# A change to a kernel

A Trainium2 kernel in raw Bass. Each change is traced through the code before it is run; then its result is given, and at the end why.

## The inputs

From the reference program:

~~~python
D_MODEL = 1024
BATCH = 1
SEQ = 512
DEPTH = 2
GRID_W = 64
CTX_LEN = 256
CONV_DIM = 512
CONV_K = 31
ML_HEADS = 4
ML_HEAD_DIM = 128
ML_DIM = ML_HEADS * ML_HEAD_DIM
ML_CHUNK = 128
MLA_HEADS = 8
QK_NOPE = 64
QK_ROPE = 32
V_HEAD = 64
Q_LORA = 768
KV_LORA = 256
ROPE_THETA = 10000.0
ROPE_FREQ = QK_ROPE // 4
MLA_SCALE = (QK_NOPE + QK_ROPE) ** -0.5
Q_BLOCK = 128
D_FF = 4 * D_MODEL
N_BRANCH = 3
LN_EPS = 1e-5
COLS = (2 * CONV_DIM, 3 * ML_DIM, ML_DIM, 4 * ML_HEADS, Q_LORA, KV_LORA, QK_ROPE, N_BRANCH * D_MODEL)
IN_SPLITS = tuple(int(s) for s in np.cumsum(COLS)[:-1])
N_IN = int(sum(COLS))
OFF_GIF = COLS[0] + COLS[1] + COLS[2]
DEPTH_2 = 1
PLE_DIM = 256
D_MIX = D_MODEL
W_GRP = D_MIX // 4
N_HEADS_GRP = 4
HEAD_DIM = W_GRP // N_HEADS_GRP
GMLP_CHUNK = 128
RGLRU_CONV = 4
RGLRU_C = 8.0
HGRN_CHUNK = 64
POOL_WINDOWS = (2, 4, 8, 16)
D_FF_2 = 2816
FFN_CONV = 3
EPS = 1e-6
COLS_A = 2 * W_GRP
COLS_B = 2 * W_GRP
COLS_C = 4 * W_GRP
COLS_D = W_GRP
OFF_B = COLS_A
def setup_inputs(seed=0):
    out = dict(first_inputs(seed))
    for name, value in second_inputs(seed + 1).items():
        if name != "x":
            out[name + "_2"] = value
    return out
def setup_inputs(seed=0):
    import zlib
    import numpy as np
    out = dict(_drawn_inputs(seed))
    spreads = {}
    factors = {'ctx': 6.951,
     'c_ctx': 6.052,
     'b_mod': 5.621,
     'b_dw': 8.0,
     'conv_norm_g': 8.0,
     'conv_norm_b': 8.0,
     'mlstm_norm_g': 8.0,
     'q_norm_g': 8.0,
     'w_uq': 8.0,
     'kv_norm_g': 8.0,
     'w_ukv': 3.712,
     'w_mla_out': 3.668,
     'b_out': 8.0,
     'b1': 8.0,
     'b2': 8.0,
     'norm1_g_2': 3.866,
     'a_ln_g_2': 128.163,
     'a_ln_b_2': 125.559,
     'b_ba_2': 154.335,
     'b_bx_2': 58.915,
     'c_norm_g_2': 86.627,
     'norm2_g_2': 13.272,
     'ffn_conv_b_2': 13.236,
     'norm3_g_2': 200.0,
     'final_g_2': 24.188,
     'a_bs_2': 17.13,
     'b_conv_b_2': 20.849,
     'd_scale_2': 13.355,
     'p_2': 8.0,
     'w_pe_2': 8.0,
     'w_pg_2': 8.0}
    for name, (base, spread) in spreads.items():
        noise = np.random.default_rng([zlib.crc32(name.encode()), seed]).standard_normal(out[name].shape)
        drawn = base * np.exp(spread * noise) if base else spread * noise
        out[name] = jnp.asarray(drawn.astype(out[name].dtype))
    for name, factor in factors.items():
        out[name] = (out[name] * factor).astype(out[name].dtype)
    return out
~~~

## The kernel

This version passes the check below. Parts that the changes do not touch are left out, as marked.

~~~python
from contextlib import ExitStack
import numpy as np
import concourse.bass as bass
from concourse import mybir
F32 = mybir.dt.float32
F32R = mybir.dt.float32r
I32 = mybir.dt.int32
ALU = mybir.AluOpType
ACT = mybir.ActivationFunctionType
AX = mybir.AxisListType
P = 128
D = 1024
KT = D // P
# ... lines 14 to 45 left out
        self.sem, self.before = sem, 0
    def at(self, k):
        return self.before + k
# ... lines 49 to 132 left out
        for name, src, at in tile:
# ... lines 134 to 152 left out
def plan_weights(core, a):
    runs, core.runs = [], {}
    def add(name, groups, loads, body=4, split=True, looped=True, kts=None):
        before = runs[-1] if runs else None
        run = Run(name, before.first + before.groups if runs else 0, groups, loads, body,
                  [split] * body if isinstance(split, bool) else split,
# ... lines 159 to 161 left out
        core.runs[name] = run
# ... lines 163 to 220 left out
    core.run_list = runs
    core.n_groups = runs[-1].first + runs[-1].groups
def load_weights(core, sp, upto):
    for run in core.run_list:
# ... lines 225 to 228 left out
        def load(i, q, n_of_i):
# ... lines 230 to 232 left out
            if not isinstance(n, int) or n >= SLOTS:
# ... lines 234 to 251 left out
    core.loaded = max(core.loaded, min(upto, core.n_groups))
# ... lines 253 to 263 left out
def high_part(core, act, run, i, q):
    slot = landed(core, act, run, i, q)
    order = [x for x in range(run.body) if run.split[x]]
    at = order.index(q) - LEAD
    if isinstance(i, int) and i == 0 and at < 0:
        split = [r.first + g for r in core.run_list for g in range(r.groups) if r.split[g % r.body]]
        at = split.index(run.first + q) - LEAD
# ... lines 271 to 276 left out
def low_part(core, pool, run, i, q):
# ... lines 278 to 280 left out
    pool.tensor_tensor(core.ring_low[:, split_slot(run, q), 0:n], core.ring[:, (run.first + q) % SLOTS, 0:n],
                                 high.bitcast(F32), ALU.subtract).then_inc(core.split_ready.sem, 1)
# ... lines 283 to 303 left out
def bodies(eng, n, before=0):
# ... lines 305 to 312 left out
    at = order.index(q) + LEAD
# ... lines 314 to 325 left out
def gemm(core, f, width=T):
    return bank(core, 2 * f, width)
def product(core, pe, run, i, q, use, f, high, low, kts=KT, width=T, first=True, last=True, m=P, ready=None, cuts=None, between=None, late=0, ks=None, done=True):
# ... lines 329 to 340 left out
        for a, b, at in cuts:
# ... lines 342 to 345 left out
        for a, b, at in cuts:
# ... lines 347 to 361 left out
def paired_products(core, pe, run, q, use, f, high, low, ready, width=T, cuts=None, between=None):
# ... lines 363 to 368 left out
        for a, b, at in cuts:
# ... lines 370 to 373 left out
        for a, b, at in cuts:
# ... lines 375 to 391 left out
        if between is not None and k in between:
# ... lines 393 to 397 left out
def first_products(core, pe, run):
# ... lines 399 to 409 left out
    for k in range(KT):
        if 0 < k < KT - 1:
            core.first.make_rows(pe, k + 1)
        pe.wait_ge(u.high_made.sem, u.high_made.at(k + 1))
# ... lines 414 to 447 left out
def view(core, at, n, width=T):
    return core.arena[:, at:at + n * width].rearrange("p (f t) -> p f t", t=width)
A_QT, A_KT, A_VA, A_SIGO = 0, 3072, 6144, 9240
# ... lines 451 to 468 left out
def col(core, name, k=0, n=1):
# ... lines 470 to 472 left out
        self.core, self.source = core, a["first_modulation"]
# ... lines 474 to 520 left out
    core.tokens_in = [core.flag(f"tokens_loaded{k}") for k in range(KT)]
    core.constants_in, core.vectors_in, cond_in = (core.flag(n + "_loaded") for n in ("constants", "vectors", "conditions"))
    core.cleared, cond_ready = core.flag("rows_cleared"), core.flag("conditions_ready")
# ... lines 524 to 587 left out
    for at in (8, 32):
# ... lines 589 to 593 left out
class Features:
    def __init__(self, core, high, low):
        self.core, self.high, self.low = core, high, low
        self.made, self.high_made, self.ready = core.flag("features_made"), core.flag("features_high_made"), core.flag("features_ready")
        self.pool_ready = core.flag("features_ready_from_pool")
    def split_high(self, act, raw, k, w):
        act.wait_ge(self.made.sem, self.made.at(k + 1))
        act.activation(self.high[:, k, 0:w], raw, ACT.Copy).then_inc(self.high_made.sem, 1)
    def split_low(self, eng, raw, k, w):
        eng.wait_ge(self.high_made.sem, self.high_made.at(k + 1))
        ready = self.pool_ready if eng is self.core.nc.gpsimd else self.ready
        eng.tensor_tensor(self.low[:, k, 0:w], raw, self.high[:, k, 0:w].bitcast(F32), ALU.subtract).then_inc(ready.sem, 1)
    def gain_high(self, act, x, gain, k, w):
        act.activation(self.high[:, k, 0:w], x, ACT.Copy, scale=gain).then_inc(self.high_made.sem, 1)
    def gain_low(self, dve, x, gain, k, w):
        dve.wait_ge(self.high_made.sem, self.high_made.at(k + 1))
        self.core.nc.vector.scalar_tensor_tensor(self.low[:, k, 0:w], x, gain, self.high[:, k, 0:w].bitcast(F32), ALU.mult,
                                                 ALU.subtract).then_inc(self.ready.sem, 1)
    def gain_passed(self, n):
        self.high_made.passed(n)
# ... lines 614 to 623 left out
    def passed(self, n, from_pool=0):
        self.made.passed(n)
        self.high_made.passed(n)
# ... lines 627 to 629 left out
class Modulated(Features):
    def modulate(self, l, shift, scale, w, tmp, act_tiles=ACT_TILES):
        mod = self.core.mod[l]
        self.w, self.tmp, self.act_tiles = w, tmp, act_tiles
# ... lines 634 to 636 left out
    def make_high(self, act, tiles=range(KT), free=None):
        for k in tiles:
# ... lines 639 to 643 left out
            ins.then_inc(self.high_made.sem, 1)
            if k in self.act_tiles:
                self.wait(act, k - 2)
                for j, a, b in self.spans:
                    ins = act.activation(self.tmp[:, k % 2, a:b], self.core.x[:, k, a:b], ACT.Identity, scale=self.scale(k, j),
                                         bias=self.shift(k, j))
                ins.then_inc(self.made_by_act.sem, 1)
    def make_low(self, dve, tiles=range(KT), free=None):
        for k in range(tiles[0], tiles[-1] + 2):
            if k in tiles and k not in self.act_tiles:
                if k >= 2:
                    self.wait(dve, k - 2)
                for j, a, b in self.spans:
                    ins = dve.tensor_scalar(self.tmp[:, k % 2, a:b], self.core.x[:, k, a:b], self.scale(k, j),
# ... lines 658 to 661 left out
    def make_low_in_turn(self, dve, k):
        if k >= 2:
            self.wait(dve, k - 2)
        for j, a, b in self.spans:
            ins = dve.tensor_scalar(self.tmp[:, k % 2, a:b], self.core.x[:, k, a:b], self.scale(k, j), self.shift(k, j), ALU.mult,
# ... lines 667 to 669 left out
    def low_part(self, dve, k, free=None):
# ... lines 671 to 675 left out
        dve.wait_ge(self.high_made.sem, self.high_made.at(k + 1))
        if free is not None:
            free(dve, k)
        dve.tensor_tensor(self.low[:, k, 0:self.w], self.tmp[:, k % 2, 0:self.w], self.high[:, k, 0:self.w].bitcast(F32),
                          ALU.subtract).then_inc(self.ready.sem, 1)
    def passed(self):
        self.made.passed(KT - len(self.act_tiles))
        self.made_by_act.passed(len(self.act_tiles))
        self.high_made.passed(KT)
# ... lines 685 to 704 left out
def project_stage(core, l, seam=None):
# ... lines 706 to 725 left out
    sig, tmp = view(core, A_SIGO, 2), view(core, A_SIGO + 2 * T, 2)
    squares, partial, rstd = view(core, A_QT, 4), view(core, A_KT, 2), view(core, A_KT, 4)
# ... lines 728 to 732 left out
    if seam is None:
        core.u.modulate(l, 0, 1, T, tmp, act_tiles=())
# ... lines 735 to 750 left out
    def _(pool):
# ... lines 752 to 761 left out
        for g in range(12):
            low_part(core, pool, *group("qkv", g))
            if g == gates_after + 1:
# ... lines 765 to 767 left out
                nc.gpsimd.tensor_tensor(logsig, below, logsig, ALU.subtract).then_inc(log_ready.sem, 1)
    @block.tensor
    def _(pe):
        high, low = core.u.operands()
        for n, (name, g) in enumerate(order):
# ... lines 773 to 786 left out
            if (name, g) == ("cq", 4):
# ... lines 788 to 790 left out
                spread_sums(core, pe, lambda j: gemm(core, 2), [(j, squares[:, j, 0:wx]) for j in range(4)], lambda j: True,
                            lambda j: j >= 2).then_inc(half_summed.sem, 1)
            elif name == "small":
                pe.wait_ge(squared.sem, squared.at(8))
                spread_sums(core, pe, lambda j: gemm(core, 2 + j // 2), [(j, squares[:, j, 0:(wx, T)[j // 2]]) for j in range(4)],
# ... lines 796 to 822 left out
    def _(act):
# ... lines 824 to 854 left out
        for n, (name, g) in enumerate(order):
# ... lines 856 to 884 left out
            elif name == "cq":
                if g >= 4:
                    act.wait_ge(half_summed.sem, half_summed.at(1))
                act.activation(squares[:, g % 4, 0:w], src, ACT.Square, bias=col(core, f"b_cq{l}", g)).then_inc(squared.sem, 1)
                act.activation(cq[:, g, 0:w], src, ACT.Identity, bias=col(core, f"b_cq{l}", g)).then_inc(free[f].sem, 1)
            elif name == "ckv":
                act.activation(squares[:, 2 + g, 0:w], src, ACT.Square, bias=col(core, f"b_ckv{l}", g)).then_inc(squared.sem, 1)
# ... lines 892 to 929 left out
    def _(dve):
# ... lines 931 to 970 left out
        def gate_rows():
# ... lines 972 to 993 left out
            for d in range(2):
                row(nc.vector.tensor_tensor(rows[rd[d], G, :], turned_rows[32 * d:32 * d + 4, :], rows[rd[d], B_, :], ALU.subtract))
# ... lines 996 to 1010 left out
            args(nc.vector.tensor_tensor(chunked(rows[both_rows, F_, :]), mrow[both_rows, 0:6].unsqueeze(2).to_broadcast([36, NT, P]),
                                         chunked(maximum[both_rows]), ALU.subtract))
            args(nc.vector.scalar_tensor_tensor(rows[both_rows, B_, :], rows[both_rows, B_, :], -1.0, maximum[both_rows], ALU.mult,
                                                ALU.subtract))
            for d in range(2):
                nc.vector.tensor_tensor(chunked(rows[rd[d], W_, :]), chunked(rows[rd[d], G, :]), ends[d].to_broadcast([4, NT, P]),
                                        ALU.subtract).then_inc(args_ready.sem, 1)
            for d in range(2):
                nc.vector.tensor_tensor(mrow[rd[d], 6:12], mrow[rd[d], 0:6], ends[d].rearrange("p c o -> p (c o)"),
                                        ALU.subtract).then_inc(args_ready.sem, 1)
# ... lines 1021 to 1070 left out
class SquareSum:
    def __init__(self, core, dve, tmp):
        self.nc, self.dve, self.tmp, self.total, self.step = core.nc, dve, tmp, core.square_sum, core.flag("square_step")
        self.nc.vector.memset(self.total, 0.0).then_inc(self.step.sem, 1)
    def add(self, x, n, before=0):
        self.dve.wait_ge(self.step.sem, self.step.at(2 * n + 1) + 2 * before)
        self.nc.vector.tensor_tensor(self.tmp, x, x, ALU.mult).then_inc(self.step.sem, 1)
        self.dve.wait_ge(self.step.sem, self.step.at(2 * n + 2) + 2 * before)
        self.nc.vector.tensor_tensor(self.total, self.total, self.tmp, ALU.add).then_inc(self.step.sem, 1)
class TokenScale:
    def __init__(self, core, rstd, half, squares, count=D, name="token"):
        self.core, self.rstd, self.half, self.squares, self.count = core, rstd, half, squares, count
        self.summed, self.logged, self.step = (core.flag(f"{name}_{n}") for n in ("summed", "logged", "step"))
    def sum(self, pe):
        total = self.core.flag("square_step")
        pe.wait_ge(total.sem, total.at(0))
        pe.matmul(self.squares, self.core.ones, self.core.square_sum, start=True, stop=True).then_inc(self.summed.sem, 1)
    def first_guess(self, act):
        act.wait_ge(self.summed.sem, self.summed.at(1))
        act.activation(self.rstd, self.squares, ACT.Ln, scale=1.0 / self.count, bias=self.core.eps[:, 1:2]).then_inc(self.logged.sem, 1)
        act.wait_ge(self.logged.sem, self.logged.at(1))
        act.activation(self.rstd, self.rstd, ACT.Exp, scale=-0.5).then_inc(self.step.sem, 1)
    def refine(self, dve):
        v, step = self.core.nc.vector, self.step
        dve.wait_ge(self.logged.sem, self.logged.at(1))
        v.tensor_scalar(self.half, self.squares, -0.5 / self.count, -0.5 * RMS_EPS, ALU.mult, ALU.add).then_inc(step.sem, 1)
# ... lines 1097 to 1108 left out
        self.core, self.kt, self.va, self.gates = core, view(core, A_KT, 4), va_view(core), Gates(core)
# ... lines 1110 to 1121 left out
        copied, at = (self.s["k_copied"], i) if i < self.early else (self.s["v_copied"], 4)
# ... lines 1123 to 1179 left out
def attention_stage(core, l):
# ... lines 1181 to 1189 left out
    at = NT * MLA_HEADS * VH
# ... lines 1191 to 1224 left out
    squares, partial, mean, half = keys_of[0:4], keys_of[0], keys_of[0], keys_of[1]
# ... lines 1226 to 1275 left out
    def _(pe):
# ... lines 1277 to 1312 left out
        conv_sums([squares[f][:, 0:wz] for f in range(4)])
# ... lines 1314 to 1505 left out
    def _(act):
# ... lines 1507 to 1545 left out
        for f in range(4):
            act.wait_ge(c["centered"].sem, c["centered"].at(f + 1))
            act.activation(squares[f][:, 0:wz], z[:, f, 0:wz], ACT.Square).then_inc(c["squared"].sem, 1)
# ... lines 1549 to 1652 left out
    def _(dve):
# ... lines 1654 to 1685 left out
        def query_low(p, j):
            dve.wait_ge(s["rounded"].sem, s["rounded"].at(4 * p + 2 * j + 1))
            nc.vector.tensor_tensor(low_queries[p][j][0:QH, 0:wq], queries[j][0:QH, p, 0:wq], round_queries[p][j][0:QH, 0:wq].bitcast(F32),
                                    ALU.subtract).then_inc(s["query_low"].sem, 1)
        def key_low(p, j):
            dve.wait_ge(s["rounded"].sem, s["rounded"].at(4 * p + 2 * j + 2))
            nc.vector.tensor_tensor(low_keys[p][j][0:QH, :], keys_of[2 * p + j][0:QH, :], round_keys[p][j][0:QH, :].bitcast(F32),
                                    ALU.subtract).then_inc(s["key_low"].sem, 1)
# ... lines 1694 to 1819 left out
    at = R_CQ
# ... lines 1821 to 1831 left out
    at = R_GIF - 2 * 532
# ... lines 1833 to 2069 left out
    core.head_norm = HeadNorm(core, l, s, hs, mean_var, shift, sigo, mla, mla_out, ntk, len(outs), n_steps, pool_steps[outs[-1]],
                              heads_of_act, lambda dve: moments(dve, stat_late), lambda dve: denominator(dve, n_steps - 1), divide_late)
class LateModulation:
    def __init__(self, core, l, a, heads_out):
        self.core, self.l, self.n = core, l, 2 if l == 0 else 1
# ... lines 2075 to 2138 left out
class HeadNorm:
    def __init__(self, core, l, s, hs, mean_var, shift, sigo, mla, mla_out, ntk, n_outs, n_steps, n_added, of_act, late_moments,
                 last_denominator, divide_late):
        self.core, self.l, self.s, self.hs, self.mean_var, self.shift, self.sigo = core, l, s, hs, mean_var, shift, sigo
# ... lines 2143 to 2188 left out
    def scale(self, dve):
# ... lines 2190 to 2196 left out
        for h in (0, 3):
            for c in range(self.ntk):
                z = self.hs[:, c, h, :]
                vector.tensor_scalar(z, z, v[:, c, h, 0:1], v[:, c, h, 1:2], ALU.subtract, ALU.mult).then_inc(s["scaled"].sem, 1)
# ... lines 2201 to 2229 left out
def merge_stage(core, l, late):
# ... lines 2231 to 2237 left out
    high_made, split_made = core.flag("branch_high_made"), core.flag("branch_split_made")
# ... lines 2239 to 2285 left out
    def _(act):
# ... lines 2287 to 2290 left out
        for b, run in enumerate(runs):
# ... lines 2292 to 2294 left out
            for k in range(4):
                if b == 0:
                    norm.free_branch(act, k)
                act.activation(core.y.high[:, k, 0:w], branches[b][:, k, 0:w], ACT.Copy).then_inc(high_made.sem, 1)
# ... lines 2299 to 2302 left out
            for i, last in bodies(act, 4, 1 if b == 0 else 0):
# ... lines 2304 to 2314 left out
                if b == 0 and isinstance(i, int) and i == 0:
# ... lines 2316 to 2329 left out
    def _(dve):
        def split_merged(k):
            dve.wait_ge(merged_high.sem, merged_high.at(k + 1))
            nc.vector.tensor_tensor(core.u.low[:, k, 0:w], merged[:, k, 0:w], core.u.high[:, k, 0:w].bitcast(F32),
                                    ALU.subtract).then_inc(merged_split.sem, 1)
# ... lines 2335 to 2340 left out
        for b, run in enumerate(runs):
            for k in range(4):
                if b == 0 and k == 1:
                    norm.divide_late(dve, 1)
                dve.wait_ge(high_made.sem, high_made.at(4 * b + k + 1))
                nc.vector.tensor_tensor(core.y.low[:, k, 0:w], branches[b][:, k, 0:w], core.y.high[:, k, 0:w].bitcast(F32),
                                        ALU.subtract).then_inc(split_made.sem, 1)
            if b == 1:
                late.make_conditions(dve)
            for i, last in bodies(dve, 4, 1) if b == 0 else [(i, i == 3) for i in range(4)]:
                for f in range(2):
# ... lines 2352 to 2357 left out
                    m = merged[:, i * 2 + f, 0:w] if isinstance(i, int) else merged[:, bass.ds(i * 2 + f, 1), 0:w].rearrange("p f t -> p (f t)")
# ... lines 2359 to 2365 left out
                if b == 0 and isinstance(i, int) and i == 0:
# ... lines 2367 to 2377 left out
    high_made.passed(12)
# ... lines 2379 to 2386 left out
def scale_residual(core, act, l, g, bias, spans, after=None):
# ... lines 2388 to 2400 left out
def add_total(core, dve, k, w, x_ready, before=0):
# ... lines 2402 to 2409 left out
class Seam:
    def __init__(self, core, l, following, ranges, tiles, cols, gains, spans, first_gain, first_bias):
        self.core, self.nc, self.l, self.following, self.ranges = core, core.nc, l, following, ranges
# ... lines 2413 to 2435 left out
        at = 5 * 512 + TC if j == 2 else 7 * 512 + 8 * j
# ... lines 2437 to 2499 left out
    def add_tile(self, dve, k, a, b, late):
        v, x = self.nc.vector, self.core.x
        total, squares, y = self.total[:, a:b], self.square_total[:, a:b], self.y[k % 2][:, a:b]
# ... lines 2503 to 2513 left out
        if 0 < k < KT - 1:
# ... lines 2515 to 2517 left out
            v.tensor_tensor(squares, squares, y, ALU.add).then_inc(self.s["square_step"].sem, 1)
# ... lines 2519 to 2524 left out
    def chain(self, dve, h, between=(), behind=()):
        v, step = self.nc.vector, self.s["chain"].sem
        at = 1 + 8 * h
# ... lines 2528 to 2530 left out
        v.scalar_tensor_tensor(mean, self.of_tokens(1, h), 1.0 / D, shift, ALU.mult, ALU.subtract).then_inc(step, 1)
# ... lines 2532 to 2537 left out
        v.scalar_tensor_tensor(var, self.of_tokens(2, h), 1.0 / D, mean, ALU.mult, ALU.subtract).then_inc(step, 1)
# ... lines 2539 to 2551 left out
    def square(self, act, k, a, b, n):
        self.wait(act, "y_made", n)
        out = self.square_total if k == 0 else self.y[k % 2]
        act.activation(out[:, a:b], self.y[k % 2][:, a:b], ACT.Square).then_inc(self.s["squared"].sem, 1)
# ... lines 2556 to 2603 left out
    def low(self, eng, h, k):
# ... lines 2605 to 2609 left out
        eng.tensor_tensor(self.operand(self.u.low, k, h), self.pending(k, h), self.operand(self.u.high, k, h).bitcast(F32),
                          ALU.subtract).then_inc(self.s["ready"].sem, 1)
# ... lines 2612 to 2650 left out
class GateRates:
    def __init__(self, core):
        self.core, self.nc = core, core.nc
# ... lines 2654 to 2662 left out
    def begin(self, dve):
        self.link(dve, self.nc.vector.tensor_tensor(self.lt, self.c_lb, self.c_lb, ALU.subtract))
# ... lines 2665 to 2669 left out
    def lower_bound(self, dve):
# ... lines 2671 to 2673 left out
        self.link(dve, self.nc.vector.tensor_tensor(self.lb, self.lt, self.lt, ALU.subtract))
# ... lines 2675 to 2690 left out
class TokenSquares:
    def __init__(self, core, seam, rstd, cols):
        self.core, self.nc, self.seam, self.rstd = core, core.nc, seam, rstd
# ... lines 2694 to 2698 left out
    def square(self, act, tiles):
        seam = self.seam
        for k in tiles:
            if k >= 3:
                self.wait(act, "added", k - 2)
            act.activation(seam.y[k % 2] if k else seam.square_total, self.core.x[:, k, 0:TX], ACT.Square,
# ... lines 2705 to 2750 left out
def out_mlp_stage(core, l, seam):
# ... lines 2752 to 2759 left out
    hidden_high, hidden_low = core.hidden.high, core.hidden.low
    s = {n: core.flag("om_" + n) for n in (
        "gain_step", "gains_split", "u_high", "u_split", "shift_summed", "shift_ready", "y_made", "squared",
        "square_step", "summed", "square_summed", "mean_ready", "var_step", "logged", "rstd_step", "cols_made", "evicted",
        "relu_ready", "high_made", "squares_made", "hidden_ready", "centered", "normalised")}
    tile = lambda n: core.arena[:, n * T:(n + 1) * T]
    pre, tmp, squares = (tile(n) for n in range(3))
# ... lines 2767 to 2769 left out
    own = lambda i, q: int(isinstance(i, int) and i == 0 and q == 1)
# ... lines 2771 to 2783 left out
        core.gate_rates = GateRates(core)
# ... lines 2785 to 2797 left out
    def _(pe):
# ... lines 2799 to 2820 left out
        for i in range(quarters):
# ... lines 2822 to 2825 left out
                product(core, pe, run, i, q, use(i, q), q % 2, high, low, cuts=cuts)
            hidden = (lambda k, a, b: hidden_high[:, k, a:b]), (lambda k, a, b: hidden_low[:, k, a:b])
            hidden_ready = lambda k: pe.wait_ge(s["hidden_ready"].sem, s["hidden_ready"].at(8 * i + k + 1))
            if i < quarters - 1:
                for q in range(KT):
                    product(core, pe, run, i, KT + q, use(i, KT + q), q % 2, *hidden, width=w, late=0 if q else 2, ready=None if q else hidden_ready)
                continue
            def shift():
                pe.wait_ge(free[0].sem, added(0))
                seam.sum_shift(pe)
            between = {1: shift, KT - 1: lambda: seam.sum_early(pe, 0)}
            for q in range(KT):
                split_here = seam.split and q >= KT - 2
                product(core, pe, run, i, KT + q, use(i, KT + q), q % 2, *hidden, width=w, late=0 if q else 2, ready=None if q else hidden_ready,
                        between=between.get(q), cuts=[(0, TX, 0)] if split_here else None,
                        done=seam.s["half_done"] if split_here else True)
            if seam.split:
                for half in range(2):
                    product(core, pe, run, i, 2 * KT - 2, use(i, 2 * KT - 2), 0, *hidden, cuts=[(TX, T, TX)],
                            ks=range(4 * half, 4 * half + 4), first=half == 0, last=half == 1, done=half == 1)
                    if half == 0:
                        pe.wait_ge(free[1].sem, added(KT - 1))
                        seam.sum_last(pe, 0)
                seam.spread(pe, 0)
                product(core, pe, run, i, 2 * KT - 1, use(i, 2 * KT - 1), 1, *hidden, cuts=[(TX, T, TX)])
            else:
                pe.wait_ge(free[1].sem, added(KT - 1))
                seam.sum_last(pe, 0)
                seam.spread(pe, 0)
    @block.scalar
    def _(act):
        scale_residual(core, act, l, 2, f"b_out{l}", spans)
        act.wait_ge(s["gain_step"].sem, s["gain_step"].at(3))
        for n, source in enumerate((gain, bias)):
            act.activation(u.high[:, :, w + n * ns:w + (n + 1) * ns], source, ACT.Copy).then_inc(s["gain_step"].sem, 1)
        def square(tiles):
            for t in tiles:
                act.wait_ge(s["y_made"].sem, s["y_made"].at(t + 1))
                act.activation(y[t % 2][:, 0:w], y[t % 2][:, 0:w], ACT.Square).then_inc(s["squared"].sem, 1)
        for k in range(KT):
            g = k + LEAD
            if g < KT:
                high_part(core, act, run_out, g // 4, g % 4)
            else:
                high_part(core, act, run, 0, g - KT)
            if k == KT - 1:
                square(made(KT - 2))
            act.wait_ge(free[k % 2].sem, evictions(k))
            for j, (a, b) in enumerate(spans):
                ins = act.activation(u.high[:, k, a:b], core.x[:, k, a:b], ACT.Copy, scale=gain[:, k, j:j + 1])
            ins.then_inc(s["u_high"].sem, 1)
            if k == 1:
                act.wait_ge(s["shift_summed"].sem, s["shift_summed"].at(1))
                act.activation(shift[:, 0:w], gemm(core, 3, w), ACT.Copy, scale=1.0 / P).then_inc(s["shift_ready"].sem, 1)
            if k < KT - 2:
                square(made(k))
        square(made(KT - 1))
        act.wait_ge(s["y_made"].sem, s["y_made"].at(KT))
        act.activation(y[1][:, 0:w], y[1][:, 0:w], ACT.Square).then_inc(s["squared"].sem, 1)
        act.activation(core.eps[:, 3:4], core.eps[:, 0:1], ACT.Ln)
        act.wait_ge(s["var_step"].sem, s["var_step"].at(1))
        act.activation(mean[:, 0:w], gemm(core, 2, w), ACT.Copy, scale=1.0 / D).then_inc(s["mean_ready"].sem, 1)
        act.wait_ge(s["var_step"].sem, s["var_step"].at(3))
        act.activation(rstd[:, 0:w], var[:, 0:w], ACT.Ln, bias=core.eps[:, 0:1]).then_inc(s["logged"].sem, 1)
        ahead(core, act, run, 0, 0, False)
        act.wait_ge(s["logged"].sem, s["logged"].at(1))
        act.activation(rstd[:, 0:w], rstd[:, 0:w], ACT.Exp, scale=-0.5).then_inc(s["rstd_step"].sem, 1)
        if not both:
            core.gate_rates.exponents(act)
        act.activation(core.eps[:, 3:4], core.eps[:, 0:1], ACT.Relu)
        ahead(core, act, run, 0, 1, False)
        def residual(q):
            act.wait_ge(s["normalised"].sem, s["normalised"].at(q + 1))
            for j, (a, b) in enumerate(spans):
                ins = act.activation(core.x[:, q, a:b], core.x[:, q, a:b], ACT.Identity, scale=res_gain[:, q:q + 1],
                                     bias=res_bias[:, q, j:j + 1])
            ins.then_inc(scaled.sem, 1)
        for i, last in bodies(act, quarters, 1):
            for q in range(KT):
                first_here = isinstance(i, int) and i == 0
# ... lines 2906 to 2917 stand in the diff
                if isinstance(i, int) and i == 0:
                    for n in (0, 1) if q == 0 else range(q + 1, min(q + 2, KT)):
                        residual(n)
                ahead(core, act, run, i, KT + q, last)
                if not last:
                    continue
                columns = seam.ranges[0] if q >= KT - 2 else (0, w)
                if q == 1:
                    seam.square(act, 0, *columns, 1)
                if q == KT - 1 and not seam.split:
                    high_part(core, act, core.runs[seam.following], 0, 0)
                if q:
                    seam.square(act, q, *columns, q + 1)
                if q == KT - 2:
                    act.activation(core.eps[:, 3:4], core.eps[:, 0:1], ACT.Sqrt)
        seam.root(act, 0)
    @block.vector
    def _(dve):
        gate_bias(core, dve, l, 2, f"b_out{l}", ns)
        if not both:
            core.gate_rates.begin(dve)
        step = s["gain_step"]
        norm_gain, norm_bias = (col(core, f"ln1_{n}{l}", 0, KT).unsqueeze(2).to_broadcast([P, KT, ns]) for n in "gb")
        mod = core.mod[l]
        nc.vector.tensor_tensor(gain, mod[:, 32:40, 0:ns], norm_gain, ALU.mult).then_inc(step.sem, 1)
        nc.vector.tensor_tensor(bias, mod[:, 32:40, 0:ns], norm_bias, ALU.mult).then_inc(step.sem, 1)
        dve.wait_ge(step.sem, step.at(2))
        nc.vector.tensor_tensor(bias, bias, mod[:, 24:32, 0:ns], ALU.add).then_inc(step.sem, 1)
        dve.wait_ge(step.sem, step.at(5))
        for n, source in enumerate((gain, bias)):
            at = w + n * ns
            nc.vector.tensor_tensor(u.low[:, :, at:at + ns], source, u.high[:, :, at:at + ns].bitcast(F32), ALU.subtract)\
                .then_inc(s["gains_split"].sem, 1)
        def center(t):
            dve.wait_ge(s["shift_ready"].sem, s["shift_ready"].at(1))
            if t >= 2:
                dve.wait_ge(s["square_step"].sem, s["square_step"].at(t - 1))
            nc.vector.tensor_tensor(y[t % 2][:, 0:w], core.x[:, t, 0:w], shift[:, 0:w], ALU.subtract).then_inc(s["y_made"].sem, 1)
        def add_square(t):
            dve.wait_ge(s["squared"].sem, s["squared"].at(t + 1))
            if t:
                dve.wait_ge(s["square_step"].sem, s["square_step"].at(t))
                nc.vector.tensor_tensor(square_total[:, 0:w], square_total[:, 0:w], y[t % 2][:, 0:w], ALU.add)\
                    .then_inc(s["square_step"].sem, 1)
            else:
                nc.vector.tensor_copy(square_total[:, 0:w], y[0][:, 0:w]).then_inc(s["square_step"].sem, 1)
        def add_branch(q, gates, ready, n=ns):
            ready()
            for j, (a, b) in enumerate(spans[0:n]):
                x = core.x[:, q, a:b]
                ins = nc.vector.scalar_tensor_tensor(x, gemm(core, q % 2)[:, a:b], mod[:, gates + q, j:j + 1], x, ALU.mult, ALU.add)
            ins.then_inc(free[q % 2].sem, 1)
        for k in range(KT):
            dve.wait_ge(used.sem, group_done(core, run_out, k // 4, k % 4))
            add_branch(k, 16, lambda: dve.wait_ge(scaled.sem, scaled.at(k + 1)))
            add_total(core, dve, k, w, lambda: dve.wait_ge(free[k % 2].sem, evictions(k)))
            if k == KT - 1:
                add_square(k - 2)
                center(k - 1)
                center(k)
            dve.wait_ge(s["u_high"].sem, s["u_high"].at(k + 1))
            for j, (a, b) in enumerate(spans):
                ins = nc.vector.scalar_tensor_tensor(u.low[:, k, a:b], core.x[:, k, a:b], gain[:, k, j:j + 1],
                                                     u.high[:, k, a:b].bitcast(F32), ALU.mult, ALU.subtract)
            ins.then_inc(s["u_split"].sem, 1)
            if 0 < k < KT - 1:
                for t in made(k - 1):
                    add_square(t)
                for t in made(k):
                    center(t)
        add_square(KT - 2)
        add_square(KT - 1)
        nc.vector.tensor_tensor(core.gated_bias[:, :, 0:ns], mod[:, 40:48, 0:ns],
                                col(core, f"b2{l}", 0, KT).unsqueeze(2).to_broadcast([P, KT, ns]),
                                ALU.mult).then_inc(core.flag("gated_bias_ready").sem, 1)
        nc.vector.tensor_scalar(res_gain, col(core, f"ln1_g{l}", 0, KT), ALPHA, None, ALU.mult).then_inc(step.sem, 1)
        ready = core.flag("gated_bias_ready")
        dve.wait_ge(ready.sem, ready.at(2))
        nc.vector.scalar_tensor_tensor(res_bias, norm_bias, ALPHA, core.gated_bias[:, :, 0:ns], ALU.mult, ALU.add).then_inc(step.sem, 1)
        step = s["var_step"]
        dve.wait_ge(s["summed"].sem, s["summed"].at(1))
        nc.vector.scalar_tensor_tensor(half[:, 0:w], gemm(core, 2, w), 1.0 / D, shift[:, 0:w], ALU.mult, ALU.subtract).then_inc(step.sem, 1)
        dve.wait_ge(step.sem, step.at(1))
        nc.vector.tensor_tensor(half[:, 0:w], half[:, 0:w], half[:, 0:w], ALU.mult).then_inc(step.sem, 1)
        dve.wait_ge(step.sem, step.at(2))
        dve.wait_ge(s["square_summed"].sem, s["square_summed"].at(1))
        nc.vector.scalar_tensor_tensor(var[:, 0:w], gemm(core, 3, w), 1.0 / D, half[:, 0:w], ALU.mult, ALU.subtract).then_inc(step.sem, 1)
        dve.wait_ge(step.sem, step.at(3))
        nc.vector.tensor_scalar(half[:, 0:w], var[:, 0:w], -0.5, -0.5 * LN_EPS, ALU.mult, ALU.add).then_inc(step.sem, 1)
        dve.wait_ge(step.sem, step.at(4))
        dve.wait_ge(s["mean_ready"].sem, s["mean_ready"].at(1))
        def evict(i, q):
            cols, to = cols_of[own(i, q)], pre_of[own(i, q)]
            dve.wait_ge(used.sem, group_done(core, run, i, q))
            nc.vector.tensor_scalar(cols[:, 0:ns], extra(q % 2)[:, 0:ns], -1.0, None, ALU.mult).then_inc(s["cols_made"].sem, 1)
            nc.vector.tensor_scalar(cols[:, ns:2 * ns], extra(q % 2)[:, ns:2 * ns],
                                    core.vec[:, bass.ds(i * 8 + core.cols[f"b1{l}"] + q, 1)], None, ALU.add)\
                .then_inc(s["cols_made"].sem, 1)
            dve.wait_ge(s["cols_made"].sem, s["cols_made"].at(2 * q + 2) + 16 * i)
            for j, (a, b, piece) in enumerate(pieces):
                ins = nc.vector.scalar_tensor_tensor(piece(to), piece(mean), cols[:, j:j + 1], result[j](q % 2), ALU.mult, ALU.add)
            ins.then_inc(free[q % 2].sem, 1)
        for q in range(2):
            evict(0, q)
        step = s["rstd_step"]
        for n in range(2):
            dve.wait_ge(step.sem, step.at(1 + n))
            nc.vector.tensor_tensor(half[:, 0:w], half[:, 0:w], rstd[:, 0:w], ALU.mult).then_inc(step.sem, 1)
        dve.wait_ge(step.sem, step.at(3))
        nc.vector.scalar_tensor_tensor(rstd[:, 0:w], half[:, 0:w], 1.5, rstd[:, 0:w], ALU.add, ALU.mult).then_inc(step.sem, 1)
        dve.wait_ge(step.sem, step.at(4))
        def normalise(q):
            x = core.x[:, q, 0:w]
# ... lines 3031 to 3049 stand in the diff
                if last and not both:
                    rates = core.gate_rates
                    if q == 1:
                        rates.lower_bound(dve)
                    elif q == 2:
                        rates.ratio(dve)
                    elif q == 3:
                        rates.terms(dve, 15, 7)
                    elif q == 4:
                        rates.terms(dve, 7, 1)
                    elif q == 5:
                        rates.rates(dve)
                first_here = isinstance(i, int) and i == 0
                if first_here:
                    for n in (0, 1) if q == 0 else range(q + 1, min(q + 2, KT)):
                        normalise(n)
                split_here = last and seam.split and q >= KT - 2
                if split_here:
                    seam.wait(dve, "half_done", q - KT + 3)
                else:
                    dve.wait_ge(used.sem, group_done(core, run, i, KT + q))
                dve.wait_ge(scaled.sem, scaled.at(KT + q + 1 if first_here else 2 * KT))
                add_branch(q, 40, lambda: dve.wait_ge(free[q % 2].sem, free[q % 2].at(4 + 4 + q // 2 + 1) + 8 * i), 1 if split_here else ns)
                if last:
                    dve.wait_ge(free[q % 2].sem, added(q))
                    seam.add_tile(dve, q, *(seam.ranges[0] if split_here else (0, w)), False)
        seam.chain(dve, 0, (0, 1), (2, 3))
    core.flag("total_step").passed(KT)
    core.flag("gated_bias_ready").passed(2)
    scaled.passed(2 * KT)
    for f in free[0:2]:
        f.passed(KT // 2 + 8 * quarters)
    hidden = 8 * quarters
    merged_split.passed(KT)
    for n, k in (("gain_step", 7), ("gains_split", 2), ("u_high", KT), ("u_split", KT),
                 ("shift_summed", 1), ("shift_ready", 1), ("y_made", KT), ("squared", KT), ("square_step", KT), ("summed", 1),
                 ("square_summed", 1), ("mean_ready", 1), ("var_step", 4), ("logged", 1), ("rstd_step", 4), ("cols_made", 2 * hidden),
                 ("evicted", hidden), ("relu_ready", hidden), ("high_made", hidden), ("squares_made", hidden),
                 ("hidden_ready", hidden), ("centered", KT), ("normalised", KT)):
        s[n].passed(k)
CHUNK = P
LEVELS = 7
POOL_PAD, XB_PAD, FFN_PAD = 16, 3, 2
ZU, ZV, ZB, ZGB, ZQ, ZF, ZI, ZG, ZD = range(0, 18, 2)
IN2_ORDER = [part + f for part in (ZF, ZB, ZQ, ZV, ZI, ZD, ZU, ZG, ZGB) for f in range(2)]
S_MIX, S_CONST, S_SCRATCH = 0, 8 * TX, 8 * TX + N_SECOND
ARENA2 = 28518 - 18 * TX
BY_DVE = (4, 5, 6, 7)
MIX_ORDER = (6, 7, 0, 1, 2, 3, 4, 5)
def s_view(core, at, n):
    return core.arena[:, at:at + n * TX].rearrange("p (f t) -> p f t", t=TX)
def second_memory(core):
    core.mix = s_view(core, S_MIX, 8)
    levels = core.arena[:, S_CONST:S_CONST + 8 * P].bitcast(I32)
    core.levels = levels.rearrange("p (l t) -> p l t", t=P)
    core.pool_inv = s_view(core, S_CONST + 8 * P, 2)
    at = [S_SCRATCH]
    def take(n):
        at[0] += n
        assert at[0] <= ARENA2
        return core.arena[:, at[0] - n:at[0]]
    core.xb = take(2 * (TX + XB_PAD)).rearrange("p (f t) -> p f t", f=2)
    core.xd = take(2 * (TX + POOL_PAD)).rearrange("p (f t) -> p f t", f=2)
    core.diag = take(6 * P).rearrange("p (m e) -> p m e", e=P)
    core.ws = take(4 * P).rearrange("p (h s) -> p h s", s=P)
    core.bs = take(4 * P)[0:1, :]
    core.take = take
def mixer_stage(core, a, seam):
    nc, run = core.nc, core.runs["in2"]
    used, free, split, take = core.weights_used, core.tile_free, core.u, core.take
    z, mix = core.z, core.mix
    x = lambda k: core.x[:, k, 0:TX]
    gain = lambda k: col(core, "norm1_g", k)
    pair = lambda at: z[:, at:at + 2]
    flat = lambda ap: ap.rearrange("p f t -> p (f t)")
    wide = lambda: take(2 * TX).rearrange("p (f t) -> p f t", t=TX)
    slot_of = {g: i for i, g in enumerate(IN2_ORDER)}
    seam.y, seam.square_total, seam.pend = [mix[:, 0], mix[:, 1]], mix[:, 2], [mix[:, n] for n in (4, 5, 6)]
    x_sum = TokenSquares(core, seam, z[:, ZD], core.small[:, 16:32])
    spare = z[:, ZD + 1]
# ... lines 3130 to 3182 left out
    at = {}
# ... lines 3184 to 3186 left out
    def _(dve):
# ... lines 3188 to 3216 left out
        def args_of(lev):
# ... lines 3218 to 3220 left out
            nc.vector.tensor_tensor(flat(facs[lev % 2]).rearrange("p (b t) -> p b t", t=2 * m), blocks, pivot,
                                    ALU.subtract).then_inc(args.sem, 1)
# ... lines 3223 to 3249 left out
        seam.make(dve, 0, range(KT), last=True)
# ... lines 3251 to 3264 left out
        link(nc.vector.tensor_tensor(chunked(facs[1]), last.to_broadcast([P, 8, CHUNK]), chunked(bb), ALU.subtract))
# ... lines 3266 to 3287 left out
        for lev in range(LEVELS + 1):
# ... lines 3289 to 3294 left out
            if lev == 1:
                recurrence_inputs()
                dve.wait_ge(mean_ready.sem, mean_ready.at(1))
                for f in range(2):
                    nc.vector.tensor_tensor(v[:, f], v[:, f], value_mean, ALU.subtract).then_inc(centered.sem, 1)
# ... lines 3300 to 3328 left out
        def split_mix(k):
            n = MIX_ORDER.index(k)
            dve.wait_ge(mix_high.sem, mix_high.at(n + 1))
            nc.vector.tensor_tensor(split.low[:, k, :], mix[:, k], split.high[:, k, :].bitcast(F32), ALU.subtract)\
# ... lines 3333 to 3350 left out
    def _(pool):
# ... lines 3352 to 3362 left out
        def window(lev):
# ... lines 3364 to 3370 left out
            link(nc.gpsimd.tensor_tensor(pooled[r, k], pooled[r, k], core.xd[r, k, POOL_PAD:], ALU.subtract))
# ... lines 3372 to 3549 left out
    def _(act):
# ... lines 3551 to 3566 left out
        for i in range(run.groups):
# ... lines 3568 to 3620 left out
            if i == 8:
                for f in range(2):
                    act.wait_ge(centered.sem, centered.at(f + 1))
                    act.activation(value_squares[:, f], v[:, f], ACT.Square).then_inc(v_squared.sem, 1)
# ... lines 3625 to 3645 left out
            if i == 16:
# ... lines 3647 to 3649 left out
                for f in range(2):
                    act.wait_ge(summed.sem, summed.at(f + 1))
                    act.activation(sq[:, f], pairs_bank(f), ACT.Square).then_inc(squared_o.sem, 1)
# ... lines 3653 to 3689 left out
def out2_stage(core):
# ... lines 3691 to 3722 left out
    def _(dve):
        squares = SquareSum(core, dve, core.arena[:, S_SCRATCH:S_SCRATCH + TX])
        for k in range(KT):
# ... lines 3726 to 3729 left out
            squares.add(x(k), k)
# ... lines 3731 to 3735 left out
def ffn_stage(core):
# ... lines 3737 to 3745 left out
    gelu, made, high_made = core.flag("ffn_gelu"), core.flag("ffn_made"), core.flag("ffn_high_made")
# ... lines 3747 to 3787 left out
    def _(act):
# ... lines 3789 to 3791 left out
        for i, last in bodies(act, run.groups // 4, 1):
            for n in range(2):
                for f in range(2):
                    if not (isinstance(i, int) and i == n == f == 0):
# ... lines 3796 to 3801 left out
                act.activation(tile(acted_high, i * 2 + n), conv[:, n, 0], ACT.Copy).then_inc(high_made.sem, 1)
# ... lines 3803 to 3812 left out
    def _(dve):
# ... lines 3814 to 3817 left out
        with dve.Fori(0, run.groups // 4) as i:
            for n in range(2):
# ... lines 3820 to 3837 left out
                dve.wait_ge(high_made.sem, high_made.at(n + 1) + 2 * i)
                nc.vector.tensor_tensor(tile(acted_low, j), conv[:, n, 0], tile(acted_high, j).bitcast(F32), ALU.subtract)\
                    .then_inc(low_made.sem, 1)
        squares = SquareSum(core, dve, rstd)
        for k in range(KT):
# ... lines 3843 to 3846 left out
            squares.add(x(k), k)
# ... lines 3848 to 3854 left out
    high_made.passed(n_f)
# ... lines 3856 to 3858 left out
def ple_stage(core, a, out):
# ... lines 3860 to 3934 left out
    def _(act):
# ... lines 3936 to 3950 left out
        for f in range(2):
            act.wait_ge(added.sem, added.at(late + f + 1))
            act.activation(late_squares[f], x(late + f), ACT.Square).then_inc(squared_late.sem, 1)
# ... lines 3954 to 3960 left out
    def _(dve):
        scale.refine(dve)
        dve.wait_ge(scale.step.sem, scale.step.at(5))
        squares = SquareSum(core, dve, core.arena[:, 4096:4096 + TX])
        for i in range(rounds):
# ... lines 3966 to 3970 left out
            for f in range(2):
# ... lines 3972 to 3980 left out
                if k < late:
                    dve.wait_ge(added.sem, added.at(k + 1))
                    squares.add(x(k), k)
# ... lines 3984 to 4004 left out
    core.square_sum = core.space(core.all, "square_sum", TX)
    core.p_input = a["p_columns"].rearrange("(f p) t -> p f t", p=P)
# ... lines 4007 to 4017 left out
        core.u = core.u3
# ... lines 4019 to 4029 left out
    core = Core()
    core.nc = nc
# ... lines 4032 to 4042 left out
        core.flag, core.retire = signal, retire
        core.weights_landed = [ctx.enter_context(nc.semaphore(f"weights_landed{s}")) for s in range(SLOTS)]
        core.weights_used, core.high_ready, core.split_ready = signal("weights_used"), signal("high_parts_ready"), signal("weights_split")
        core.tile_free = [signal(f"product_tile{f}_free") for f in range(4)]
        core.ps = ctx.enter_context(nc.psum_tensor("ps", [P, 8 * 512], F32))[:, :]
        core.ring = sb("weight_ring", [P, SLOTS, SLOT])
        core.ring_high, core.ring_low = (ctx.enter_context(nc.sbuf_tensor(f"weights_{part}", [P, LEAD, SLOT], F32R))
                                         for part in ("high", "low"))
        core.ring_ends = [nc.alloc_sbuf_tensor_at(f"ring_ends{n}", [P, LEAD, SLOT], F32, offset=nc.sbuf_base - 4 * (2 - n) * LEAD * SLOT)[:, :, :]
                          for n in range(2)]
        x = sb("x_features", [P, KT * T])
        core.x = x[:, :].rearrange("p (f t) -> p f t", t=T)
# ... lines 4055 to 4060 left out
        core.block = blocks.enter_context(nc.Block())
# ... lines 4062 to 4064 left out
        core.space, core.features, core.all = space, features, ctx
        core.base = sb("constants", [P, N_BASE])[:, :]
        core.ident, core.late, core.halves = (core.base[:, n * P:(n + 1) * P] for n in range(3))
        core.misc = core.base[:, 3 * P:]
        core.cond_pick = core.misc[:, 4 * P:4 * P + 4]
        core.ones = sb("ones", [P, P])[:, :]
        core.eps = sb("eps", [P, 4])[:, :]
        core.vec = sb("vectors", [P, N_VECTORS])[:, :]
        core.mod = [sb(f"modulation{l}", [P, 48, 2])[:, :, :] for l in range(DEPTH)]
        core.cond = sb("conditions", [P, KT, COND_ROWS])[:, :, :]
        core.small = sb("small", [P, 64])[:, :]
        core.gated_bias = core.small[:, 32:48].rearrange("p (f j) -> p f j", j=2)
        core.cols = cols
        core.loaded = 0
        core.rope_input, core.rope_loaded, core.rope_weights = a["rope"], signal("rope_loaded"), signal("rope_weights_landed")
# ... lines 4080 to 4153 left out
    laid_out.update(base=base, rope=rope, second=second)
# ... lines 4155 to 4161 left out
~~~

## The check

Each version is built for the chip and then run in the instruction-level simulator with its race detector on. The run must end, and the outputs must be finite and agree with the reference within bounds. A version can fail by a data race, a semaphore race, a deadlock, NaN or inf, wrong values, a read of memory that it has not written, or a refusal by the build. The simulator fills memory that was never written with NaN and refuses most reads of bytes that still belong to an earlier tile.

## Change 1, to the kernel above

~~~diff
--- before.py
+++ after.py
@@ -2906,12 +2906,17 @@
                 if first_here and q >= 2:
                     ahead(core, act, run, i, q, last)
                 act.wait_ge(s["evicted"].sem, s["evicted"].at(q + 1) + 8 * i)
+                if q:
+                    act.wait_ge(s["squares_made"].sem, s["squares_made"].at(q) + 8 * i)
                 for j, (a, b, _) in enumerate(pieces):
                     ins = act.activation(tmp[:, a:b], pre_of[own(i, q)][:, a:b], ACT.Relu,
                                          bias=cols_of[own(i, q)][:, ns + j:ns + j + 1])
                 ins.then_inc(s["relu_ready"].sem, 1)
                 act.wait_ge(s["relu_ready"].sem, s["relu_ready"].at(q + 1) + 8 * i)
                 act.activation(hidden_high[:, q, 0:w], tmp[:, 0:w], ACT.Square).then_inc(s["high_made"].sem, 1)
+                if q < KT - 1:
+                    act.wait_ge(s["hidden_ready"].sem, s["hidden_ready"].at(q) + 8 * i)
+                    act.activation(squares[:, 0:w], tmp[:, 0:w], ACT.Square).then_inc(s["squares_made"].sem, 1)
                 if not first_here:
                     ahead(core, act, run, i, q, last)
             for q in range(KT):
@@ -3031,19 +3036,26 @@
             nc.vector.tensor_tensor(x, x, mean[:, 0:w], ALU.subtract).then_inc(s["centered"].sem, 1)
             dve.wait_ge(s["centered"].sem, s["centered"].at(q + 1))
             nc.vector.tensor_tensor(x, x, rstd[:, 0:w], ALU.mult).then_inc(s["normalised"].sem, 1)
+        def hidden_rest(i, q):
+            dve.wait_ge(s["squares_made"].sem, s["squares_made"].at(q + 1) + 8 * i)
+            dve.wait_ge(s["high_made"].sem, s["high_made"].at(q + 1) + 8 * i)
+            nc.vector.tensor_tensor(hidden_low[:, q, 0:w], squares[:, 0:w], hidden_high[:, q, 0:w].bitcast(F32),
+                                    ALU.subtract).then_inc(s["hidden_ready"].sem, 1)
         for i, last in bodies(dve, quarters, 1):
             for q in range(KT):
-                if not (isinstance(i, int) and i == 0 and q < 2):
+                first_here = isinstance(i, int) and i == 0
+                if not (first_here and q < 2):
+                    dve.wait_ge(s["relu_ready"].sem, s["relu_ready"].at(q - 1 if first_here and q == 2 else q) + 8 * i)
                     evict(i, q)
                 made_here = pre_of[own(i, q)][:, 0:w]
                 dve.wait_ge(free[q % 2].sem, free[q % 2].at(4 + q // 2 + 2) + 8 * i)
                 nc.vector.tensor_tensor(made_here, made_here, rstd[:, 0:w], ALU.mult).then_inc(s["evicted"].sem, 1)
-                dve.wait_ge(s["relu_ready"].sem, s["relu_ready"].at(q + 1) + 8 * i)
-                nc.vector.tensor_tensor(squares[:, 0:w], tmp[:, 0:w], tmp[:, 0:w], ALU.mult).then_inc(s["squares_made"].sem, 1)
-                dve.wait_ge(s["squares_made"].sem, s["squares_made"].at(q + 1) + 8 * i)
-                dve.wait_ge(s["high_made"].sem, s["high_made"].at(q + 1) + 8 * i)
-                nc.vector.tensor_tensor(hidden_low[:, q, 0:w], squares[:, 0:w], hidden_high[:, q, 0:w].bitcast(F32),
-                                        ALU.subtract).then_inc(s["hidden_ready"].sem, 1)
+                if q:
+                    hidden_rest(i, q - 1)
+            dve.wait_ge(s["relu_ready"].sem, s["relu_ready"].at(KT) + 8 * i)
+            dve.wait_ge(s["hidden_ready"].sem, s["hidden_ready"].at(KT - 1) + 8 * i)
+            nc.vector.tensor_tensor(squares[:, 0:w], tmp[:, 0:w], tmp[:, 0:w], ALU.mult).then_inc(s["squares_made"].sem, 1)
+            hidden_rest(i, KT - 1)
             if last:
                 seam.fold_gains(dve)
             for q in range(KT):
~~~

### Trace

1. The diff by hunk.
- Hunk 1 (ScalarE, first `q` loop of `out_mlp_stage`): adds a wait on `squares_made` before the Relu for `q > 0`. For `q < 7` it adds a wait on `hidden_ready` and a Square from `tmp` into `squares` that increments `squares_made`.
- Hunk 2 (VectorE): moves the subtraction into `hidden_rest`, issued one tile late. It adds a `relu_ready` wait before `evict`. It removes the per-tile `tmp*tmp` and its `relu_ready.at(q + 1)` wait. After the loop it adds a `tmp*tmp` for tile 7 and `hidden_rest(i, 7)`.
- Touched: `tmp`, `squares`, `pre_of`, `cols_of`, `hidden_high`, `hidden_low`. KT = 8. All values below are relative to `before`.

2. Counts per trip `i`. `squares_made` gets 7 increments from ScalarE (q = 0..6) and 1 from VectorE, 8 in all. `hidden_ready` gets 7 from the loop (q = 1..7) and 1 after it, also 8. Both agree with `hidden = 8 * quarters` in the `passed` list.

3. Two engines now increment `squares_made`. Can a wait be met by different increments?
- VectorE's increment follows its own wait `squares_made.at(7) + 8i` in `hidden_rest(i, 6)`, so it is number 8i+8.
- ScalarE's first increment of trip i+1 follows `hidden_ready.at(0) + 8(i+1)`, raised by `hidden_rest(i, 7)`, which waited for `squares_made` 8i+8.
- Each value has one producer, so this closes.

4. `tmp`, ScalarE readers. Relu q overwrites `tmp`. Two Squares of tile q-1 read it: the first increments `high_made`, the second `squares_made`. Relu q waits on `squares_made.at(q) + 8i`, which is the second Square.
- In the old code `evicted(q+1)` followed VectorE's wait on `high_made.at(q)`, which put the first Square before Relu q by semaphore. Now `evicted` for tile q is raised before `hidden_rest(i, q-1)`, so that chain is gone.
- Is the first Square still covered? It precedes the second Square on the same queue. The Trainium skill, "PSUM — Partial Sum Buffer", states that the ScalarE queue is strict FIFO and that an increment attached to an engine instruction fires on completion. The order of the first Square's read before Relu q's write rests on that FIFO plus the wait on the later Square. No semaphore names it directly.
- For q = 0 of trip i+1: `evicted` 8i+9 follows `hidden_rest(i, 7)` on VectorE, which waited on `squares_made` and `high_made` 8i+8. Both the VectorE `tmp*tmp` and the first Square of tile 7 are complete.

5. `tmp`, VectorE reader. The new `tmp*tmp` waits on `relu_ready.at(KT) + 8i`, which is Relu 7. Written data is read.

6. `squares`.
- ScalarE writes tile q after `hidden_ready.at(q) + 8i`, meaning `hidden_rest(i, q-1)` has finished reading. For i = 1, q = 0 the value is 8, raised by `hidden_rest(0, 7)`. For i = 0, q = 0 it is 0 and is met at once. That write still follows `evicted` 1, the same VectorE point at which the old code first wrote `squares`.
- Write after write on ScalarE: Square q-1 → `squares_made` → `hidden_rest` → `hidden_ready` → Square q.
- VectorE's write for tile 7 waits on `hidden_ready.at(7) + 8i`, so its own read in `hidden_rest(i, 6)` is complete.
- `hidden_rest` reads after both of its waits. The operand is SBUF fp32 on both sides, and Square is already used on `tmp` one line above.

7. `pre` and `cols` against the Relu reader. `evict(i, q)` overwrites `pre_of[own]` and `cols_of[own]`, which Relu reads. `own` is 1 only at (0, 1).
- (0, 2): the wait is `relu_ready` 1, Relu 0, the last reader of buffer 0. Relu 1 reads buffer 1.
- (0, 3): the wait is 3, Relu 2, buffer 0.
- (1, 0): the wait is 8, Relu 7 of trip 0.
- (1, 1): `own` = 0, the wait is 9, Relu 0 of trip 1.
- Last trip, q = 7: the wait is 8i+7, Relu 6.
- Every overwrite waits for its reader. The definitions of `pre_of` and `cols_of` are left out. `evict(0, 0)` and `evict(0, 1)` run back to back before any Relu in the unchanged code, which fits two separate buffers.

8. The multiply `made_here *= rstd` waits on `free[q % 2]`, raised by its own `evict`. This is unchanged. At (0, 1) it now runs without waiting for Relu 0, but it touches buffer 1 only, and Relu 0 reads buffer 0.

9. Deadlock among the new waits, trip 0.
- VectorE: mult 0 (`evicted` 1), mult 1 (`evicted` 2), then `hidden_rest(0, 0)` waits for `squares_made` 1 and `high_made` 1.
- ScalarE, q = 0: Relu, Square, wait `hidden_ready` 0, Square. VectorE proceeds and `hidden_ready` becomes 1.
- ScalarE, q = 1: `evicted` 2 and `squares_made` 1 are met. Relu, Square, `hidden_ready` 1 is met, Square.
- VectorE, q = 2: `relu_ready` 1, evict, `evicted` 3, `hidden_rest(0, 1)`.
- General q: ScalarE's wait on `hidden_ready(q)` needs `hidden_rest(q-1)`, issued after `evict(q)` and mult q. Both are already done, since Relu q needed `evicted(q+1)`. That call needs only tile q-1's Squares.

10. The `ahead` calls. Does `evict(i, q)` need a product whose weights ScalarE has not yet split?
- `evict(i, q)` waits on `group_done(run, i, q)`. In the old code Relu q also needed this through `evicted`, with the same `ahead` calls issued before it.
- The calls keep their places. The new waits in ScalarE's step q depend on VectorE's step q only.
- VectorE's `evict(i, q)` waits for Relu q-1 as before, and no longer for its Squares.
- `hidden_ready(q)` now needs `group_done(i, q)`. TensorE waits on `hidden_ready` only in product KT+0, after all eight first products in program order. No cycle is formed. The bodies of `ahead` and `product` are left out.

11. `hidden_low` and `hidden_high` against TensorE's reads in the previous trip. The writes move later or stay in place. In trip i+1 they follow `evict(i+1, ·)`, whose `used` wait covers the earlier matmuls. TensorE's wait `hidden_ready.at(8i + k + 1)` still matches tile k, since the increments remain in tile order.

12. Values. `hidden_low = squares − hidden_high` takes tile q on both sides: `tmp` holds tile q until `squares_made(q+1)`. For tiles 0 to 6, `squares` now comes from ScalarE's Square. The Trainium skill, "ScalarE: Activation LUTs", lists square at a budget of 1 ULP, so the change in the sum high + low is at rounding level. `q` is a Python integer in every trip, so `if q:` and `q < KT - 1` build inside a looped body.

13. Weighing. Counts balance, the shared semaphore is ordered, and no cycle appears. The riskiest access is Relu q overwriting `tmp` while the `high_made` Square of tile q-1 is covered only indirectly. The closing line is `act.wait_ge(s["squares_made"].sem, s["squares_made"].at(q) + 8 * i)`, which waits on a later instruction of the same FIFO queue. If the detector demands a direct wait there, a data race is reported. The forecast is a pass, with that race as the main remaining risk.

Verdict before the run: it passes the check (chance of passing: 80 in 100).

### Result

The version passed the check. It also gave the right result on a Trainium2 chip.

## Why change 1 passed

A near version failed with a data race:

~~~text
RaceCondition: Single-core race (core 0)
WRITE(arena) without proper synchronization with prior op READ(arena) which is Activation instruction #532, but this WRITE is only synchronized with Activation instructions through #530.
Prior Instruction I-11955 : ACT Activation wait:S[at_rows_copied_86]>=8 out=[dt.float32@arena_set+1536:[[12312, 128], [1, 768]]] in=[dt.float32@arena_set+768:[[12312, 128], [1, 768]], 0, 1, 0] func=ActivationFunctionType.Square  update:S[at_odd_rows_copied_87]++1
[cut]
~~~

From that version to this one:

~~~diff
--- before.py
+++ after.py
@@ -2907,4 +2907,6 @@
                     ahead(core, act, run, i, q, last)
                 act.wait_ge(s["evicted"].sem, s["evicted"].at(q + 1) + 8 * i)
+                if q:
+                    act.wait_ge(s["squares_made"].sem, s["squares_made"].at(q) + 8 * i)
                 for j, (a, b, _) in enumerate(pieces):
                     ins = act.activation(tmp[:, a:b], pre_of[own(i, q)][:, a:b], ACT.Relu,
~~~

The weakest place is `tmp`, which Relu q overwrites while two ScalarE Squares of tile q-1 read it. In the old kernel, VectorE raised `evicted` for tile q only after its waits on `squares_made` and `high_made` for tile q-1. The change moves `hidden_rest(i, q - 1)` behind that increment. For q > 0, `evicted` now reaches back to Relu q-1 at most, through the `relu_ready` wait before `evict`.

The line that restores the order is `act.wait_ge(s["squares_made"].sem, s["squares_made"].at(q) + 8 * i)`, and the near version lacks it. Its prior instruction I-11955 is a Square with input at +768 and output at +1536, 768 wide. These are tiles 1 and 2 of the arena, `tmp` and `squares`, so it is the new Square. The writer is not printed and is likely the next Relu. It was synchronized through #530, likely the previous Relu, while the reader is #532.

The rule is read from the message and the repair, with the writer inferred: a ScalarE write needs a semaphore wait or an explicit drain covering an earlier read of the same bytes even on the same engine. Coverage is counted "through" an instruction number, so waiting on the second Square also covers the `high_made` Square. The Trainium skill, "ScalarE: Activation LUTs", says back-to-back ACTIVATEs overlap, but does not say whether this write-after-read harms on the chip. The near version on a chip: not run.

The trace in hindsight. Step 4 decided it: it tied the `squares_made.at(q)` wait to the second Square. Step 13 named that line but ranked the `high_made` Square as the risk, while the near run reports the new Square. The pass settles that the detector accepts the indirect cover.

Step 10 is false in "waits for Relu q-1 as before, and no longer for its Squares". `evict(0, 2)` waits for `relu_ready` 1, Relu 0. For q = 0 of a later trip, `evict` still follows the previous trip's `hidden_rest(i, KT - 1)` and both squarings of its tile 7. Step 10 is also false in "depend on VectorE's step q only": the `squares_made` wait is met by ScalarE's own Square of tile q-1, and for q = 0 of a later trip the `hidden_ready` wait is met by the call after the previous trip's loop. Neither forms a cycle.

Step 7 rested on the left-out `pre_of` and `cols_of`; steps 10 and 11 on the left-out `ahead` and `product`.

To carry over. When a consumer step is delayed by one tile, list the waits that used to stand before each increment it now follows, and recheck every shared scratch buffer they protected. For the detector, a new ScalarE activation that reads a scratch buffer which a later ScalarE activation overwrites from another buffer must be covered by a semaphore wait or an explicit drain before that write.
